# A change to a kernel

A Trainium2 kernel in Tile for eight cores. Each change is traced through the code before it is run; then its result is given, and at the end why.

## The inputs

From the reference program:

~~~python
D_MODEL = 1024
BATCH = 1
SEQ = 128
DEPTH = 1
DEC_BATCH = 1
DEC_SEQ = 1024
PAST_LEN = 128
GRID_W = 64
RWKV_WIDTH = D_MODEL // 2
HEAD_SIZE = 64
RWKV_HEADS = RWKV_WIDTH // HEAD_SIZE
CONV_WIDTH = D_MODEL - RWKV_WIDTH
CONV_GROUPS = 8
DECAY_LORA = 64
AAA_LORA = 64
GATE_LORA = 128
D_FF = 4 * D_MODEL
RWKV_SPLITS = (RWKV_WIDTH, RWKV_WIDTH, RWKV_WIDTH, DECAY_LORA, DECAY_LORA, AAA_LORA, AAA_LORA, GATE_LORA)
RWKV_OFFSETS = [int(o) for o in np.cumsum(RWKV_SPLITS)[:-1]]
RWKV_COLS = int(sum(RWKV_SPLITS))
IN_COLS = RWKV_COLS + 3 * CONV_WIDTH
NORM_EPS = 1e-6
GN_EPS = HEAD_SIZE * 1e-5
kernel_name = "hybrid_rwkv7_shortconv_diffusion_step"
_first_inputs = setup_float32
_narrow_inputs = setup_float32
~~~

The reference program's inputs, by name, type and shape, before any split over the cores:

~~~text
x_prompt: bfloat16 [1, 128, 1024]
x_sample: bfloat16 [1, 1024, 1024]
c: bfloat16 [1, 1024]
state_rwkv_fwd: bfloat16 [1, 1, 8, 64, 64]
state_rwkv_bwd: bfloat16 [1, 1, 8, 64, 64]
c_ctx: bfloat16 [1024]
w_mod: bfloat16 [1, 1024, 6144]
b_mod: bfloat16 [1, 6144]
norm1_g: bfloat16 [1, 1024]
w_in: bfloat16 [1, 1024, 3456]
mu_shift: bfloat16 [1, 1920]
w0_f: bfloat16 [1, 512]
w_w2_f: bfloat16 [1, 64, 512]
w0_b: bfloat16 [1, 512]
w_w2_b: bfloat16 [1, 64, 512]
a0_f: bfloat16 [1, 512]
w_a2_f: bfloat16 [1, 64, 512]
a0_b: bfloat16 [1, 512]
w_a2_b: bfloat16 [1, 64, 512]
w_g2: bfloat16 [1, 128, 512]
k_k: bfloat16 [1, 512]
k_a: bfloat16 [1, 512]
r_k: bfloat16 [1, 8, 64]
ln_x_w: bfloat16 [1, 512]
ln_x_b: bfloat16 [1, 512]
conv_w: bfloat16 [1, 3, 512]
conv_gain: bfloat16 [1, 512]
w_out: bfloat16 [1, 1024, 1024]
norm2_g: bfloat16 [1, 1024]
w_ff1: bfloat16 [1, 1024, 4096]
w_ff2: bfloat16 [1, 4096, 1024]
final_g: bfloat16 [1024]
~~~

## The kernel

This version passes the check below. Parts that the changes do not touch are left out, as marked.

~~~python
import math
import ml_dtypes
import numpy as np
import concourse.bass as bass
import concourse.tile as tile
from concourse import mybir
F32 = mybir.dt.float32
BF = mybir.dt.bfloat16
F16 = mybir.dt.float16
AL = mybir.AluOpType
AF = mybir.ActivationFunctionType
ALL = [list(range(8))]
ES = math.exp(-0.5)
X8 = ("core_a", "core_b", "hbm")
def input_shard_spec():
    spec = {}
    for n in ("w0_f", "w0_b", "a0_f", "a0_b", "k_k", "k_a", "ln_x_w", "ln_x_b"):
        spec[n] = (None, X8)
    for n in ("w_w2_f", "w_w2_b", "w_a2_f", "w_a2_b", "w_g2", "conv_w"):
        spec[n] = (None, None, X8)
    spec["r_k"] = (None, X8, None)
    spec["state_rwkv_fwd"] = (None, None, X8, None, None)
    spec["state_rwkv_bwd"] = (None, None, X8, None, None)
    return spec
# ... lines 25 to 32 left out
    def add(name, a):
        nonlocal off
        a = np.asarray(a, np.float32)
        parts[name] = (off, a.shape[1])
        off += a.shape[1]
        cols.append(a)
# ... lines 39 to 42 left out
    same = (p[:, None] // 64 == c[None, :] // 64).astype(np.float32)
# ... lines 44 to 53 left out
def kernel(tc, ins, outs):
    nc = tc.nc
    V, S, P, T = nc.vector, nc.scalar, nc.gpsimd, nc.tensor
    pid = nc.partition_id()
    NT = 9
    TOK = 1152
    GR = [(0, 512), (512, 512), (1024, 128)]
    import contextlib
    es = contextlib.ExitStack()
    with es:
        P0 = es.enter_context(tc.tile_pool(name="p0", bufs=1))
        BIG = es.enter_context(tc.tile_pool(name="big", bufs=1))
        PSC = [contextlib.ExitStack()]
        PSP = [PSC[0].enter_context(tc.tile_pool(name="ps", bufs=8, space=bass.MemoryType.PSUM))]
        def bank(dt=F32, n=512):
            return PSP[0].tile([128, n], dt, name="bank", tag="bank")
        def psum_pool(name, bufs):
            PSC[0].close()
            PSC[0] = contextlib.ExitStack()
            PSP[0] = PSC[0].enter_context(tc.tile_pool(name=name, bufs=bufs, space=bass.MemoryType.PSUM))
        def pw(n):
            t = bank()
            for _ in range(n):
                T.matmul(t[:], lhsT=ident, rhs=C[:, 0:512], start=True, stop=True)
        MS = contextlib.ExitStack()
        MS.enter_context(tc.manual_schedule(engines={mybir.EngineType.SP, mybir.EngineType.Pool, mybir.EngineType.PE}))
        warmt = P0.tile([1, 8], F32, name="warmt")
        V.memset(warmt[:], 0.0)
        cs_raw = P0.tile([128, 2, 8], BF, name="cs_raw")
# ... lines 83 to 85 left out
        x_sb = BIG.tile([128, NT, 1024], BF, name="x_sb", offset=0)
        hT = BIG.tile([128, 8, TOK], BF, name="hT", offset=18432)
        w_in = BIG.tile([128, 8, 480], BF, name="w_in", offset=36864)
        wm1 = BIG.tile([128, 8, 256], BF, name="wm1", offset=44544)
        wm2 = BIG.tile([128, 8, 512], BF, name="wm2", offset=48640)
        wmv = ins["w_mod"][0].rearrange("(p j) n -> p j n", j=8)
        xo = BIG.tile([128, 2, 1024], BF, name="xo", offset=59136)
# ... lines 93 to 96 left out
        CW = cnp.shape[1]
        ctab = nc.inline_tensor(cnp, name="ctab")
        C = P0.tile([128, CW], BF, name="C")
# ... lines 100 to 102 left out
        def cst(n):
            o, w = cpos[n]
            return C[:, o:o + w]
        ident = cst("id")
        NR = 35
        CKK, CKA, CRK, CLW, CLB, CML, CMR, CMV, CCV, CA0, CN2, CCG, CFG = 0, 1, 2, 3, 4, 5, 6, 7, 8, 11, 12, 20, 28
        NR = 36
        prm = P0.tile([NR, 128], BF, name="prm")
        prx = P0.tile([3, 128], BF, name="prx")
        mu = ins["mu_shift"]
        def lds(out, in_):
            nc.sync.dma_start(out=out, in_=in_)
        w0r = P0.tile([1, 128], BF, name="w0r")
        lw = P0.tile([128, 2, 128], BF, name="lw")
        csg = P0.tile([128, 2, 8], F32, name="csg")
        cs = P0.tile([128, 8, 2], BF, name="cs")
# ... lines 119 to 121 left out
        prg = P0.tile([14, 128], BF, name="prg")
# ... lines 123 to 129 left out
        epsn = P0.tile([128, 3], F32, name="epsn")
# ... lines 131 to 133 left out
        mhalf = P0.tile([128, NT], F32, name="mhalf")
        V.memset(mhalf[:], -0.5)
        ones = P0.tile([128, 384], BF, name="ones")
# ... lines 137 to 139 left out
        row1 = P0.tile([128, 6], F32, name="row1")
        all1 = P0.tile([128, 8, 6], F32, name="all1")
        ss = P0.tile([128, 2], F32, name="ss")
        with tc.tile_pool(name="junk", bufs=1) as JP:
            jk = JP.tile([128, 2, 1024], BF, name="jk")
# ... lines 145 to 147 left out
        A2 = A2c.enter_context(tc.tile_pool(name="a2", bufs=1))
        def big(name, dt=BF, sh=None, tag=None):
            return A2.tile(sh or [128, TOK], dt, name=name, tag=tag or name)
# ... lines 151 to 158 left out
        pgb = bank(BF, 1024)
        T.transpose(pgb[:, 0:14], prg[:], ident[0:14, 0:14])
        g1c = P0.tile([128, 14], F32, name="g1c")
        V.tensor_copy(g1c[:], pgb[:, 0:14])
        V.tensor_tensor(row1[:, 0:4].rearrange("p (b v) -> p b v", v=2), pm[:, 0:4].rearrange("p (b v) -> p b v", v=2),
                        g1c[:, 8:10].unsqueeze(2).to_broadcast([128, 2, 2]), AL.add)
        with tc.collective(replica_groups=ALL, shared_outs=[all1[:]], sems=1) as cc:
            n = cc.remote_dma_broadcast_einops(all1[:], row1[:], remote_sem=cc.sems[0], repeat="R p f -> S p R f")
# ... lines 167 to 170 left out
        V.memset(w_in[:, :, 0:96], 0.0)
        V.tensor_scalar(prm[:], row1[0:NR, 4:5].to_broadcast([NR, 128]), 0.0, None, AL.mult)
        V.tensor_scalar(prx[:], row1[0:3, 4:5].to_broadcast([3, 128]), 0.0, None, AL.mult)
        V.tensor_scalar(lw[:], row1[:, 4:5].unsqueeze(2).to_broadcast([128, 2, 128]), 0.0, None, AL.mult)
        for i in range(2, 8):
            nc.sync.dma_start(out=x_sb[:, i, :], in_=ins["x_sample"][0, i * 128:(i + 1) * 128, :])
# ... lines 177 to 181 left out
        def ldp(out, in_):
            P.dma_start(out=out, in_=in_)
# ... lines 184 to 202 left out
        def rsq(out, in_, eps):
            tl = P0.tile([128, 144], F32, name="sqv", bufs=1)
            ps = out.start_partition()
            t = tl[ps:ps + in_.shape[0], 0:in_.shape[1]]
            S.activation(t, in_, AF.Sqrt, bias=eps)
            V.reciprocal(out, t)
        dg_ = BIG.tile([128, NT, 128], BF, name="dg_", offset=56832)
        pwu = bank()
        for i in range(0, 2):
            for k in range(3 - i):
                T.matmul(pwu[:], lhsT=ident, rhs=x_sb[:, i, 128 * k:128 * k + 512], start=True, stop=True)
        sh1 = P0.tile([128, 8, 2], F32, name="sh1")
        gs1 = P0.tile([128, 8, 2], F32, name="gs1")
        for i in range(4):
            V.tensor_scalar(dg_[:, i, :], ident, all1[:, i, 4:5], 32.0, AL.mult, AL.mult)
        V.tensor_copy(sh1[:].rearrange("p (r b) v -> p r (b v)", b=2), all1[:, 0:4, 0:4])
        V.tensor_scalar(gs1[:].rearrange("p (r b) v -> p r (b v)", b=2), all1[:, 4:8, 0:4], 1.0, None, AL.add)
        V.tensor_tensor(gs1[:], gs1[:], g1c[:, 0:8].unsqueeze(2).to_broadcast([128, 8, 2]), AL.mult)
        for i in range(4, 9):
            V.tensor_scalar(dg_[:, i, :], ident, all1[:, i, 4:5] if i < 8 else row1[:, 5:6], 32.0, AL.mult, AL.mult)
        def padv(z, np_):
            return (z[np_, 0:1056].rearrange("p (r c) -> p r c", c=66), z[np_, 1056:1186])
# ... lines 225 to 248 left out
        omu = P0.tile([128, 3], F32, name="omu")
        hmu = P0.tile([128, 3], F32, name="hmu")
        def mus(*a):
            pp = bank(BF, 1024)
            T.transpose(pp[:, 0:3], prx[:], ident[0:3, 0:3])
            V.tensor_scalar(omu[:], pp[:, 0:3], -1.0, 1.0, AL.mult, AL.add)
            V.tensor_scalar(hmu[:], pp[:, 0:3], 0.5, None, AL.mult)
# ... lines 256 to 271 left out
        wo = P0.tile([128, 8, 1024], BF, name="wo")
        wg2 = P0.tile([128, 64], BF, name="wg2")
        s0r = P0.tile([64, 128], BF, name="s0r")
# ... lines 275 to 283 left out
        pp = bank(BF, 1024)
        T.transpose(pp[:, 0:NR], prm[:], ident[0:NR, 0:NR])
        T.transpose(pp[64:128, 64:72], prm[0:8, 0:64], ident[0:8, 0:8])
        pc = P0.tile([128, NR], F32, name="pc")
        V.tensor_copy(pc[:, 5:NR], pp[:, 5:NR])
        V.tensor_copy(pc[0:64, 0:5], pp[0:64, 0:5])
        V.tensor_copy(pc[64:128, 0:5], pp[64:128, 64:69])
        def col(i):
            return pc[:, i:i + 1]
        hka = P0.tile([128, 3], F32, name="hka")
# ... lines 294 to 309 left out
        sqk = BIG.tile([128, 512], BF, name="sqk", offset=63232)
        nkk = P0.tile([128, 1], F32, name="nkk")
        V.tensor_scalar(nkk[:], col(CKK), -1.0, None, AL.mult)
        rkcb = P0.tile([128, 1], BF, name="rkcb")
# ... lines 314 to 319 left out
        nk = P0.tile([128, NT], F32, name="nk")
        nkh = P0.tile([128, 2, NT], BF, name="nkh")
# ... lines 322 to 337 left out
        def kkb(gi):
            i0, nt = rg[gi]
            sl = slice(i0 * 128, (i0 + nt) * 128)
            tl = slice(i0, i0 + nt)
            V.tensor_copy(nkh[:, 0, tl], nk[:, tl])
            V.tensor_tensor(nkh[:, 1, tl], nk[:, tl], nkh[:, 0, tl], AL.subtract)
            pb = bank()
            for k in range(nt):
                for q in range(2):
                    T.matmul(pb[:, k * 128:(k + 1) * 128], lhsT=nkh[:, q, i0 + k:i0 + k + 1].to_broadcast([128, 128]), rhs=ident,
                             start=(q == 0), stop=(q == 1))
            V.tensor_tensor(kkT[:, sl], pb[:, 0:nt * 128], kraw[:, sl], AL.mult)
# ... lines 350 to 353 left out
        KR = big("KR", BF, [128, TOK])
        DR = big("DR", BF, [128, 18, 3, 64])
        kt, be, ke, bee = big("kt"), big("be"), big("ke"), big("bee", tag="stmp1")
        late = {}
        P.memset(DR[:, :, 2, :], 0.0)
        grp_done = set()
        def grp(gi):
            i0, nt = rg[gi]
            n = nt * 128
            EX = big("EX%d" % gi, BF, [128, 4, n], tag="mk%d" % gi)
# ... lines 364 to 370 left out
            for k in range(nt):
                i = i0 + k
                T.matmul(pb[:, k * 128:(k + 1) * 128], lhsT=wl[:, i * 128:(i + 1) * 128], rhs=lw[:, 0, :], start=True, stop=False)
                T.matmul(pb[:, k * 128:(k + 1) * 128], lhsT=ones[0:1, 0:128], rhs=w0r[:], start=False, stop=True)
            S.activation(sw[:, i0:i0 + nt, :], pb[:, 0:n].rearrange("p (a b) -> p a b", b=128), AF.Tanh, scale=0.5)
            V.tensor_scalar(sw[:, i0:i0 + nt, :], sw[:, i0:i0 + nt, :], 0.5, 0.5, AL.mult, AL.add)
# ... lines 377 to 386 left out
            for kind in range(3):
# ... lines 388 to 393 left out
                if kind == 0:
# ... lines 395 to 397 left out
                    V.tensor_tensor(kt[:, sl], kd[:, sl], E2, AL.mult)
                    V.tensor_tensor(DR[:, c0:c1, 1, :], rT[:, sl].rearrange("p (c t) -> p c t", t=64), E1c, AL.mult)
                elif kind == 1:
                    S.activation(E0, pb[:, 0:n], AF.Exp, scale=-ES)
                else:
# ... lines 403 to 407 left out
            for d in range(2):
                hs = slice(64 * d, 64 * d + 64)
                P.tensor_tensor(DR[hs, c0:c1, 0, :], cst("i64")[hs].unsqueeze(1).to_broadcast([64, c1 - c0, 64]),
                                E1c[hs, :, (63 if d == 0 else 0):(64 if d == 0 else 1)].to_broadcast([64, c1 - c0, 64]), AL.mult)
            grp_done.add(gi)
            yield
# ... lines 414 to 429 left out
        send = P0.tile([128, 8, 144], BF, name="send")
        rcv = P0.tile([128, 8, 144], BF, name="rcv")
        HP = [slice(0, 64), slice(64, 128)]
        xT = P0.tile([128, 8, 144], BF, name="xT")
        mod2 = P0.tile([128, 4, 8, 2], F32, name="mod2")
        mexp = P0.tile([128, 4, 8, 144], BF, name="mexp")
        G1 = P0.tile([128, 576], BF, name="G1")
        G2 = P0.tile([128, 576], BF, name="G2")
        def par(ap, i0, nb, h):
            return ap.rearrange("p (i h t) -> p i h t", h=2, t=64)[:, i0:i0 + nb, h, :]
        def side_mod():
# ... lines 441 to 444 left out
            row2 = P0.tile([128, 4, 2], F32, name="row2")
            V.tensor_tensor(row2[:], pm2[:, 0:8].rearrange("p (b v) -> p b v", v=2), g1c[:, 10:14].unsqueeze(2).to_broadcast([128, 4, 2]), AL.add)
            with tc.collective(replica_groups=ALL, shared_outs=[mod2[:]], sems=1) as cc:
                n = cc.remote_dma_broadcast_einops(mod2[:].rearrange("p q (u b) v -> p (q u) (b v)", b=4), row2[:].rearrange("p b v -> p (b v)"),
# ... lines 449 to 453 left out
            nc.sync.dma_start(out=xo[0:16, 1, :], in_=ins["x_prompt"][0, bass.ds(pid * 16, 16), :])
            for _ in range(6):
                yield
            V.tensor_scalar(mod2[:, 2], mod2[:, 2], 1.0, None, AL.add)
            for v in range(2):
                V.tensor_tensor(mod2[:, 2, :, v], mod2[:, 2, :, v], pc[:, CN2:CN2 + 8], AL.mult)
            for q in (0, 2, 3):
                P.tensor_copy(mexp[:, q, :, 0:128], mod2[:, q, :, 0:1].to_broadcast([128, 8, 128]))
                P.tensor_copy(mexp[:, q, :, 128:144], mod2[:, q, :, 1:2].to_broadcast([128, 8, 16]))
            for _ in range(6):
                yield
            for g in range(2):
                pb = bank(BF, 1024)
                for k in range(4):
                    m = g * 4 + k
                    T.transpose(pb[:, k * 144:k * 144 + 128], xo[:, 0, m * 128:(m + 1) * 128], ident)
                    T.transpose(pb[:, k * 144 + 128:k * 144 + 144], xo[0:16, 1, m * 128:(m + 1) * 128], ident[0:16, 0:16])
                S.copy(xT[:, g * 4:g * 4 + 4, :], pb[:, 0:576].rearrange("p (m t) -> p m t", t=144))
                yield
        def side_v():
            for _ in zv:
                yield
            ps1 = bank()
            ps2 = bank()
            for i in range(NT):
                T.matmul(ps1[:, i * 64:(i + 1) * 64] if i < 8 else ps2[:, 0:64], lhsT=vT[0:64, i * 128:(i + 1) * 128],
                         rhs=cent if i < 8 else ident[0:64, 0:64], start=True, stop=True)
            S.copy(VT[:, 0:8], ps1[:].rearrange("p (i x) -> p i x", x=64))
            S.copy(VT[:, 8], ps2[:, 0:64])
            ps0 = bank()
            T.matmul(ps0[:, 0:64], lhsT=s0r[:], rhs=cent, start=True, stop=True)
            V.tensor_copy(Sh[0:64, 0, :], ps0[0:64, 0:64])
            V.tensor_copy(Sh[64:128, 15, :], ps0[64:128, 0:64])
            yield
            for _ in g0:
                pass
            S.activation(zl[64:80], zl[64:80], AF.Tanh, scale=0.5)
            V.tensor_scalar(zl[64:80], zl[64:80], 0.5, 0.5, AL.mult, AL.add)
            with tc.collective(replica_groups=ALL, shared_outs=[gl[:]], sems=1) as cc:
                n = cc.remote_dma_broadcast_einops(gl[:], zl[64:80], remote_sem=cc.sems[0], repeat="R p f -> S (R p) f")
                cc.wait_inc(cc.sems[0], n, acquire=[gl[:]])
        def side_conv():
            hc = big("hc", tag="rT")
            u = big("u", BF, [128, 1186], tag="f")
            P.memset(u[64:128, 0:1056].rearrange("p (r c) -> p r c", c=66)[:, :, 0:66:65], 0.0)
            P.memset(u[64:128, 1056:1186:129], 0.0)
            us, up = padv(u, slice(64, 128))
            for gi, (t0, n) in enumerate(GR):
                pb = bank()
                for k in range(8):
                    T.matmul(pb[:, 0:n], lhsT=w_in[:, k, 352:480], rhs=hT[:, k, t0:t0 + n], start=(k == 0), stop=(k == 7))
                S.copy(hc[64:128, t0:t0 + n], pb[0:64, 0:n])
                if gi < 2:
                    V.tensor_tensor(us[:, gi * 8:gi * 8 + 8, 1:65], pb[64:128, :].rearrange("p (r c) -> p r c", c=64),
                                    hc[64:128, t0:t0 + n].rearrange("p (r c) -> p r c", c=64), AL.mult)
                else:
                    V.tensor_tensor(up[:, 1:129], pb[64:128, 0:128], hc[64:128, t0:t0 + n], AL.mult)
                yield
            dcv = P0.tile([128, 3, 64], BF, name="dcv")
            for w in range(3):
                V.tensor_scalar(dcv[64:128, w, :], cst("i64")[64:128], pc[64:128, CCV + w:CCV + w + 1], None, AL.mult)
            for gi, (t0, n) in enumerate(GR):
                pb = bank()
                for w in range(3):
                    rhs = us[:, gi * 8:gi * 8 + 8, w:w + 64] if gi < 2 else up[:, w:w + 128]
                    T.matmul(pb[64:128, 0:n], lhsT=dcv[64:128, w, :], rhs=rhs, start=(w == 0), stop=(w == 2))
                if gi < 2:
                    V.tensor_tensor(send[64:128, gi * 4:gi * 4 + 4, 0:128], pb[64:128, :].rearrange("p (r c) -> p r c", c=128),
                                    gb[64:128, t0:t0 + n].rearrange("p (r c) -> p r c", c=128), AL.mult)
                else:
                    V.tensor_tensor(send[64:128, :, 128:144], pb[64:128, 0:128].rearrange("p (r c) -> p r c", c=16),
                                    gb[64:128, t0:t0 + n].rearrange("p (r c) -> p r c", c=16), AL.mult)
                yield
            with tc.collective(replica_groups=ALL, shared_outs=[rcv[64:128]], sems=1) as cc:
                n = cc.remote_dma_broadcast_einops(rcv[64:128], send[64:128], remote_sem=cc.sems[0], rearrange="R p S f -> S p R f")
                cc.wait_inc(cc.sems[0], n, acquire=[rcv[64:128]])
            for j in range(4):
                t = BIG.tile([128, 8, 1024], BF, name="w1_%d" % j, offset=4096 + 16384 * j)
                P.tensor_copy(t[64:128, 0:8:4, 0:1], send[64:128, 0:2, 143:144])
                for k in range(2):
                    nc.sync.dma_start(out=t[:, 4 * k:4 * k + 4], in_=w1v[:, 4 * k:4 * k + 4, j * 1024:(j + 1) * 1024])
                w1.append(t)
            for (i0, nb) in ((8, 1), (0, 8)):
                o0, n = i0 * 64, nb * 64
                sl = slice(o0, o0 + n)
                pbn = bank()
                pgx = bank()
                for h in range(2):
                    T.matmul(pbn[HP[h], 0:n], lhsT=rkcb[:].to_broadcast([128, 64]), rhs=par(late['pr'][:], i0, nb, h), start=True, stop=True)
                    T.matmul(pgx[HP[h], 0:n], lhsT=wg2[:], rhs=par(gl[:], i0, nb, h), start=True, stop=True)
                    V.tensor_tensor(G2[HP[h], sl].rearrange("p (k t) -> p k t", t=64),
                                    pbn[HP[h], 0:n].rearrange("p (k t) -> p k t", t=64), par(vT[0:64, :], i0, nb, h), AL.mult)
                yield
                S.activation(G1[:, sl], pgx[:, 0:n], AF.Copy, scale=col(CLW))
                V.scalar_tensor_tensor(G2[:, sl], G2[:, sl], col(CLB), pgx[:, 0:n], AL.add, AL.mult)
                yield
            for _ in range(4):
                yield
            sq2 = A2.tile([128, 8, 144], BF, name="sq2", tag="rT")
            cr = P0.tile([128, 144], F32, name="cr")
            S.activation(sq2[64:128], rcv[64:128], AF.Square)
            pb = bank()
            for r in range(8):
                T.matmul(pb[:, 0:144], lhsT=ones[64:128, 128:256], rhs=sq2[64:128, r, :], start=(r == 0), stop=(r == 7))
            yield
            rsq(cr[64:128], pb[64:128, 0:144], epsn[64:128, 0:1])
            yield
            for r in range(8):
                V.scalar_tensor_tensor(rcv[64:128, r], rcv[64:128, r], pc[64:128, CCG + r:CCG + r + 1], cr[64:128], AL.mult, AL.mult)
                yield
        MRN = big("MRN", BF, [128, 18, 3, 64])
        MKI = {0: (0, 0), 1: (0, 1), 2: (0, 2), 7: (1, 0), 6: (1, 1), 5: (1, 2), 8: (2, 0), 3: (2, 1), 4: (2, 2)}
        MKT = {}
        def mkv(i):
            a, b = MKI[i]
            if a not in MKT:
                tl = big("MK%d" % a, BF, [128, 4, 512], tag="mk%d" % a) if a < 2 else big("MK2", BF, [128, 4, 512])
                MKT[a] = tl[:].rearrange("p a x -> p (a x)")[:, 0:1920].rearrange("p (i d x) -> p i d x", i=3, d=2)
            return MKT[a][:, b]
        UUL = []
        def UUt():
            if not UUL:
                UUL.append(big("UU", BF, [128, NT, 2, 64], tag="zl"))
            return UUL[0]
        VT = big("VT", BF, [128, NT, 64])
        Sh = big("Sh", BF, [128, 18, 64], tag="e")
        Sf = P0.tile([128, 64], BF, name="Sf")
        cent = cst("cent")[0:64, 0:64]
        V.memset(Sh[0:64, 16, :], 0.0)
        V.memset(Sh[64:128, 17, :], 0.0)
        psum_pool("psw", 6)
        YB = [PSP[0].tile([128, 512], F32, name="yb%d" % g, bufs=1) for g in range(2)]
        def warm(n):
            for _ in range(n if left[0] else 0):
                T.matmul(YB[0][:, 256:512], lhsT=DR[:, 0, 2, 0:1].to_broadcast([128, 128]), rhs=C[:, 0:256], start=False, stop=False)
        for yb in YB:
            T.matmul(yb[:], lhsT=DR[:, 0, 2, 0:1].to_broadcast([128, 128]), rhs=C[:, 0:512], start=True, stop=False)
        WPc = contextlib.ExitStack()
        WP = WPc.enter_context(tc.tile_pool(name="wp", bufs=8))
        def cp(eng, o, i_):
            if eng == 0:
                S.copy(o, i_)
            else:
                V.tensor_copy(o, i_)
        def step(d, c, cn):
            dp = slice(64 * d, 64 * d + 64)
            pb = bank()
            T.matmul(pb[dp, 0:64], lhsT=MRN[dp, c, 0, :], rhs=Sh[dp, c, :], start=True, stop=True)
            o = Sf[dp, :] if cn is None else Sh[dp, cn, :]
            V.tensor_tensor(o, pb[dp, 0:64], MRN[dp, c, 2, :], AL.add)
        done = set()
        rr_ = [0]
        fb = [0, 15]
        def unit(i):
            ts_ = slice(i * 128, (i + 1) * 128)
            pt = bank(BF, 1024)
            T.transpose(pt[:, 0:128], KR[:, ts_], ident)
            T.transpose(pt[:, 128:256], ke[:, ts_], ident)
            T.transpose(pt[:, 256:384], bee[:, ts_], ident)
            TM = WP.tile([128, 512], BF, name="TM", bufs=5)
            S.copy(TM[:, 0:384], pt[:, 0:384])
            yield
            SN = WP.tile([128, 2, 3, 64], BF, name="SN")
            pgs = [bank(), bank()]
            for q in range(5):
                for d, h in ((0, 0), (1, 1), (0, 1), (1, 0)):
                    hp, ds_ = HP[h], HP[d]
                    tt = slice(i * 128 + 64 * h, i * 128 + 64 * h + 64)
                    lh = (be, be, kt, kt, KR)[q][ds_, tt]
                    rh = (KR[ds_, tt], DR[ds_, 2 * i + h, 1, :], KR[ds_, tt], DR[ds_, 2 * i + h, 1, :], be[ds_, tt])[q]
                    T.matmul(pgs[d][hp, 64 * q:64 * q + 64], lhsT=lh, rhs=rh, start=True, stop=True)
            for d in range(2):
                V.tensor_tensor(mkv(i)[:, d, :], pgs[d][:, 0:320], cst("mk%d" % d), AL.mult)
            yield
            V.tensor_tensor(SN[:, :, 2, :], mkv(i)[:, :, 0:64], cst("i64").unsqueeze(1).to_broadcast([128, 2, 64]), AL.add)
            px = bank()
            for d in range(2):
                for q in range(2):
                    for hp in HP:
                        A_, B_ = mkv(i)[hp, d, 0:64], mkv(i)[hp, d, 256:320]
                        T.matmul(px[hp, d * 128 + 64 * q:d * 128 + 64 * q + 64], lhsT=B_ if q else A_, rhs=A_ if q else B_, start=True, stop=True)
            cp(0, SN[:, :, 0:2, :], px[:, 0:256].rearrange("p (d a x) -> p d a x", d=2, a=2))
            rr_[0] += 1
            yield
            cur = SN
            for rd in range(2, 7):
                px = bank()
                for d in range(2):
                    o0 = d * 192
                    for q in range(3):
                        for hp in HP:
                            N_, X_ = cur[hp, d, 0, :], cur[hp, d, 1:3, :]
                            if q == 0 and rd < 6:
                                T.matmul(px[hp, o0:o0 + 64], lhsT=cur[hp, d, 1, :], rhs=N_, start=True, stop=True)
                            if q == 1 and rd < 5:
                                T.matmul(px[hp, o0 + 64:o0 + 192], lhsT=N_, rhs=X_, start=True, stop=False)
                            elif q == 1:
                                T.matmul(px[hp, o0 + 128:o0 + 192], lhsT=N_, rhs=cur[hp, d, 2, :], start=True, stop=False)
                            if q == 2:
                                T.matmul(px[hp, o0 + 128:o0 + 192], lhsT=ident[hp, hp], rhs=cur[hp, d, 2, :], start=False, stop=True)
                nxt = WP.tile([128, 2, 3, 64], BF, name="SN")
                pv = px[:, 0:384].rearrange("p (d a x) -> p d a x", d=2, a=3)
                if rd < 5:
                    cp(1 if rd == 3 else 0, nxt[:], pv)
                elif rd == 5:
                    cp(0, nxt[:, :, 0:3:2, :], pv[:, :, 0:3:2, :])
                else:
                    cp(1, nxt[:, :, 2, :], pv[:, :, 2, :])
                rr_[0] += 1
                cur = nxt
                yield
            pq = bank()
            for d in range(2):
                for hp in HP:
                    T.matmul(pq[hp, d * 64:d * 64 + 64], lhsT=mkv(i)[hp, d, 128:192], rhs=VT[hp, i, :], start=True, stop=True)
            S.copy(TM[:, 384:512], pq[:, 0:128])
            yield
            pw = bank()
            tq = TM[:].rearrange("p (a x) -> p a x", x=64)
            for d in range(2):
                for hp in HP:
                    T.matmul(pw[hp, d * 128:d * 128 + 128], lhsT=cur[hp, d, 2, :], rhs=tq[hp, d:d + 7:6, :], start=True, stop=True)
            Wt = WP.tile([128, 2, 64], BF, name="Wt", bufs=5)
            pwv = pw[:, 0:256].rearrange("p (d a x) -> p d a x", d=2, a=2)
            S.copy(Wt[:], pwv[:, :, 0, :])
            S.copy(UUt()[:, i], pwv[:, :, 1, :])
            yield
            pr3 = [bank(), bank()]
            for q in range(4):
                for h, d in ((0, 0), (1, 1), (0, 1), (1, 0)):
                    hp, dp = HP[h], HP[d]
                    W = Wt[hp, d, :]
                    kec = TM[hp, 128 + 64 * d:192 + 64 * d]
                    bec = TM[hp, 256 + 64 * d:320 + 64 * d]
                    lh = (W, W, kec, bec)[q]
                    rh = (bec, mkv(i)[hp, d, 64:128], VT[hp, i, :], UUt()[hp, i, d, :])[q]
                    o = min(q, 2) * 64
                    T.matmul(pr3[h][dp, o:o + 64], lhsT=lh, rhs=rh, start=(q < 3), stop=(q != 2))
            for h in range(2):
                V.tensor_tensor(MRN[:, 2 * i + h, :, :], pr3[h][:, 0:192].rearrange("p (a x) -> p a x", a=3), DR[:, 2 * i + h, :, :], AL.add)
            done.update((2 * i, 2 * i + 1))
            yield
            if i == 8:
                YB.append(bank())
                step(0, 16, 17)
                step(1, 17, 16)
                yield
                step(0, 17, None)
                step(1, 16, None)
                yield
            ylocal(i)
            yield
            if i == 8:
                yfin(8)
        slot = {8: (2, 0)}
        for k, i in enumerate((2, 3, 4, 5)):
            slot[i] = (0, k)
        for k, i in enumerate((0, 1, 6, 7)):
            slot[i] = (1, k)
        left = [4, 4, 1]
        ydone = set()
        yn = []
        YZ = [big("yz0", sh=[128, 1186], tag="zh0"), big("yz1", sh=[128, 1186], tag="zh1"), big("yz2", tag="b")]
        yloc = set()
        def ylocal(i):
            yloc.add(i)
            g, k = slot[i]
            for d in range(2):
                for q in range(2):
                    for hp in HP:
                        o = YB[g][hp, k * 64:k * 64 + 64]
                        lh = (VT[hp, i, :], UUt()[hp, i, d, :])[q]
                        rh = (mkv(i)[hp, d, 192:256], mkv(i)[hp, d, 64:128])[q]
                        T.matmul(o, lhsT=lh, rhs=rh, start=(d == 0 and q == 0 and g == 2), stop=False)
        def yfin(i):
            g, k = slot[i]
            for h in range(2):
                T.matmul(YB[g][HP[h], k * 64:k * 64 + 64], lhsT=Sh[:, 2 * i + h, :], rhs=MRN[:, 2 * i + h, 1, :],
                         start=False, stop=(left[g] == 1))
            left[g] -= 1
            if left[g] == 0:
                yn.append(ynorm(g))
        def ynorm(g):
            nb = (4, 4, 1)[g]
            n = nb * 64
            yo_ = (0, 256, 512)[g]
            sqd = YZ[0][:, yo_:yo_ + 256]
            dg = YZ[1][:, yo_:yo_ + 256]
            rbx = YZ[2][:, yo_:yo_ + 256]
            src = YB[g]
            if g == 2:
                S.copy(rbx[:, 0:n], src[:, 0:n])
                yield
                src = bank()
                T.matmul(src[:, 0:n], lhsT=cst("cent"), rhs=rbx[:, 0:n], start=True, stop=True)
            parts = (((2, 4, 0),), ((0, 2, 0), (6, 2, 2)), ((8, 1, 0),))[g]
            S.activation(sqd[:, 0:n], src[:, 0:n], AF.Square)
            for (i0, m, k0) in parts:
                V.tensor_tensor(dg[:, k0 * 64:(k0 + m) * 64], src[:, k0 * 64:(k0 + m) * 64], G1[:, i0 * 64:(i0 + m) * 64], AL.mult)
            yield
            pv = bank()
            for k in range(nb):
                T.matmul(pv[0:64, 2 * k:2 * k + 2], lhsT=sqd[:, k * 64:k * 64 + 64], rhs=cst("blk")[:, 0:128:64], start=True, stop=True)
            yr = P0.tile([64, 2 * nb], BF, name="yr%d" % g)
            with nc.allow_low_precision("the factors multiply bf16 values"):
                rsq(yr[:], pv[0:64, 0:2 * nb], epsn[0:64, 2:3])
            yield
            pv = bank()
            for k in range(nb):
                for h in range(2):
                    T.matmul(pv[HP[h], k * 64:k * 64 + 64], lhsT=yr[:, 2 * k + h:2 * k + h + 1].to_broadcast([64, 64]),
                             rhs=ident[0:64, 0:64], start=True, stop=True)
            V.tensor_tensor(dg[:, 0:n], dg[:, 0:n], pv[:, 0:n], AL.mult)
            for (i0, m, k0) in parts:
                sl = slice(i0 * 64, (i0 + m) * 64)
                dl = slice(k0 * 64, (k0 + m) * 64)
                for h in range(2):
                    hp = HP[h]
                    if i0 < 8:
                        V.tensor_tensor(send[0:64, i0:i0 + m, 64 * h:64 * h + 64], dg[hp, dl].rearrange("p (k t) -> p k t", t=64),
                                        G2[hp, sl].rearrange("p (k t) -> p k t", t=64), AL.add)
                    else:
                        V.tensor_tensor(send[0:64, 4 * h:4 * h + 4, 128:144], dg[hp, dl].rearrange("p (k t) -> p k t", t=16),
                                        G2[hp, sl].rearrange("p (k t) -> p k t", t=16), AL.add)
        PX = big("PX", BF, [128, 6, 192], tag="d")
        def prefix():
            for e in range(5):
                pb = bank()
                for d in range(2):
                    dp = HP[d]
                    c = 10 + e if d == 0 else 5 - e
                    src = e - 1 if d == 0 else 5 - e
                    if e == 0:
                        T.matmul(pb[dp, 64:128], lhsT=MRN[dp, c, 0, :], rhs=ident[dp, dp], start=True, stop=True)
                    else:
                        T.matmul(pb[dp, 0:128], lhsT=MRN[dp, c, 0, :], rhs=PX[dp, src, 0:128], start=True, stop=True)
                        T.matmul(pb[dp, 128:192], lhsT=PX[dp, src, 64:128], rhs=MRN[dp, c, 0, :], start=True, stop=True)
                for d in range(2):
                    dp = HP[d]
                    c = 10 + e if d == 0 else 5 - e
                    dst = e if d == 0 else 4 - e
                    if e == 0:
                        V.tensor_copy(PX[dp, dst, 0:64], MRN[dp, c, 2, :])
                        S.copy(PX[dp, dst, 64:128], pb[dp, 64:128])
                        V.tensor_copy(PX[dp, dst, 128:192], MRN[dp, c, 0, :])
                    else:
                        V.tensor_tensor(PX[dp, dst, 0:64], pb[dp, 0:64], MRN[dp, c, 2, :], AL.add)
                        S.copy(PX[dp, dst, 64:192], pb[dp, 64:192])
                yield
            pfx[0] = True
        pfx = [False]
        def chain():
            px = prefix()
            todo = [3, 4]
            while todo:
                n0 = len(todo)
                if fb[0] in done and fb[0] < 10:
                    step(0, fb[0], fb[0] + 1)
                    fb[0] += 1
                if fb[1] in done and fb[1] > 5:
                    step(1, fb[1], fb[1] - 1)
                    fb[1] -= 1
                if not pfx[0] and all(c in done for c in (0, 2, 4, 10, 12, 14)):
                    next(px, None)
                yield
                for i in list(todo):
                    if i in yloc and fb[0] >= 2 * i + 1 and fb[1] <= 2 * i and fb[0] == 10 and fb[1] == 5:
                        todo.remove(i)
                        if len(todo) == 0:
                            break
                if not todo:
                    break
            while not pfx[0]:
                next(px, None)
                yield
            pbs = [bank(), bank()]
            for d in range(2):
                dp = HP[d]
                for e in range(5):
                    T.matmul(pbs[d][dp, e * 64:e * 64 + 64], lhsT=PX[dp, e, 128:192], rhs=Sh[dp, 10 if d == 0 else 5, :], start=True, stop=True)
            for d in range(2):
                dp = HP[d]
                o = 11 if d == 0 else 0
                V.tensor_tensor(Sh[dp, o:o + 5, :], pbs[d][dp, 0:320].rearrange("p (e x) -> p e x", x=64), PX[dp, 0:5, 0:64], AL.add)
            yfin(3)
            yfin(4)
            for i in (2, 5, 1, 6, 0, 7):
                yfin(i)
        grp_of = {i: g for g, (i0, nt) in enumerate(rg) for i in range(i0, i0 + nt)}
        queue = [0, 1, 7, 6, 2, 5, 8, 3, 4]
        live = []
        sides = [[side_v(), grp(1), grp(2), grp(3), side_conv()], [side_mod()]]
        ch = chain()
        tick = 0
        def adv(gens):
            for g in list(gens):
                if next(g, 1) == 1:
                    gens.remove(g)
        while queue or live:
            if queue and len(live) < 4 and tick % 3 == 0 and grp_of[queue[0]] in grp_done:
                live.append(unit(queue.pop(0)))
            tick += 1
            adv(live)
            next(ch, None)
            adv(yn)
            for sd in sides:
                for _ in range(2 if sd is sides[0] and len(grp_done) < 4 else 1):
                    if sd and next(sd[0], 1) == 1:
                        sd.pop(0)
        for sd in sides:
# ... lines 864 to 871 left out
        pst = bank(BF, 1024)
        T.transpose(pst[0:64, 0:128], Sf[:], ident)
        srow = P0.tile([64, 128], BF, name="srow")
        V.tensor_copy(srow[:], pst[0:64, 0:128])
        WPc.close()
        A2c.close()
        psum_pool("ps2", 8)
        pwu1 = bank()
        for _ in range(10):
            T.matmul(pwu1[:, 0:256], lhsT=ident, rhs=C[:, 0:256], start=True, stop=True)
        B = es.enter_context(tc.tile_pool(name="b", bufs=1))
        with tc.collective(replica_groups=ALL, shared_outs=[rcv[0:64]], sems=1) as cc:
# ... lines 884 to 887 left out
        for j in range(4):
            t = B.tile([128, 32, 256], BF, name="w2_%d" % j)
            nc.sync.dma_start(out=t[:], in_=w2v[:, :, j * 256:(j + 1) * 256])
            w2.append(t)
        sall = B.tile([64, 8, 128], BF, name="sall")
# ... lines 893 to 897 left out
        MG = [(0, 3), (3, 3), (6, 2)]
        x2 = B.tile([128, 8, 144], BF, name="x2")
        x2a = B.tile([128, 8, 146], BF, name="x2a")
        V.tensor_copy(x2a[:, :, 144:146], mod2[:, 1, :, :])
        fgr = B.tile([128, 1024], BF, name="fgr")
        nc.sync.dma_start(out=fgr[:], in_=ins["final_g"][:].unsqueeze(0).to_broadcast([128, 1024]))
        sq = B.tile([128, 8, 144], BF, name="sq")
        def resid(dst, base, q, lhs_of, rhs_of, nk, after, MG, split=False):
            pend = None
            for (m0, nm_) in MG:
                ms = slice(m0, m0 + nm_)
                fst = split and m0 == 0
                pbs = [bank() for _ in range(nm_)] if fst else [bank()] * nm_
                steps = [(mm, k) for mm in range(nm_) for k in range(nk)]
                if fst:
                    steps.sort(key=lambda t: t[1] >= 24)
                for j, (mm, k) in enumerate(steps):
                    if j == nk // 2 and pend is not None:
                        pend()
                        pend = None
                    o = 0 if fst else mm * 144
                    T.matmul(pbs[mm][:, o:o + 144], lhsT=lhs_of(k, m0 + mm), rhs=rhs_of(k), start=(k == 0), stop=(k == nk - 1))
                tmp = B.tile([128, 3, 144], BF, name="tmp%d" % q, bufs=2, tag="tmpa")
# ... lines 921 to 933 left out
        def after2(m0, nm_, ms):
            V.tensor_tensor(x2a[:, ms, 0:144], x2[:, ms], mexp[:, 2, ms], AL.mult)
        resid(x2, xT, 0, lambda k, m: wo[:, k, m * 128:(m + 1) * 128], lambda k: rcv[:, k, :], 8, after2, MG)
        f1 = B.tile([128, 32, 144], BF, name="f1")
        sb = B.tile([128, 144], BF, name="sb")
        inv = B.tile([128, 144], F32, name="inv")
        ivb = B.tile([128, 144], BF, name="ivb")
        def ff1(pb, o, m, ks):
            wt = w1[m // 8]
            cofs = (m % 8) * 128
            for k in ks:
                T.matmul(pb[:, o:o + 146], lhsT=wt[:, k, cofs:cofs + 128], rhs=x2a[:, k, :], start=(k == 0), stop=(k == 7))
        def post(m, nm, views):
            tf = B.tile([128, 3, 144], BF, name="tf", bufs=2)
            for mm, (pb, o) in enumerate(views):
                for (a, b, v) in ((0, 128, 0), (128, 144, 1)):
                    V.scalar_tensor_tensor(out=tf[:, mm, a:b], in0=sb[:, a:b], scalar=pb[:, o + 144 + v:o + 145 + v], in1=pb[:, o + a:o + b],
                                           op0=AL.mult, op1=AL.add)
            rl = B.tile([128, 3, 144], BF, name="rl", bufs=2)
            S.activation(rl[:, 0:nm], tf[:, 0:nm], AF.Relu)
            V.tensor_tensor(f1[:, m:m + nm], rl[:, 0:nm], rl[:, 0:nm], AL.mult)
# ... lines 955 to 965 left out
        while m < 32:
# ... lines 967 to 971 left out
            if m == 15:
                with nc.allow_low_precision("1/ms as bf16"):
                    V.reciprocal(ivb[:], inv[:])
                P.tensor_tensor(mexp[:, 3], mexp[:, 3], ivb[:].unsqueeze(1).to_broadcast([128, 8, 144]), AL.mult)
            m += nm
        x3 = B.tile([128, 8, 144], BF, name="x3")
        ysb = BIG.tile([128, 1024], BF, name="ysb", offset=32768)
        yps = BIG.tile([16, 1024], BF, name="yps", offset=34816)
        ypn = BIG.tile([16, 1024], BF, name="ypn", offset=36864)
        yall = BIG.tile([128, 8, 1024], BF, name="yall", offset=0)
        ypall = BIG.tile([16, 8, 1024], BF, name="ypall", offset=16384)
        rall = B.tile([128, 8], F32, name="rall")
        rr3 = B.tile([128, 2], F32, name="rr3")
        cnt = [0] * 3
        pss = bank()
        with tc.collective(replica_groups=ALL, shared_outs=[yall[:], ypall[:], rall[:]], sems=3) as cc:
            def after3(m0, nm_, ms):
                ptk, ptp = bank(), bank()
                for m in range(m0, m0 + nm_):
                    T.matmul(ptk[:, (m - m0) * 128:(m - m0 + 1) * 128], lhsT=x3[:, m, 0:128], rhs=ident, start=True, stop=True)
                for m in range(m0, m0 + nm_):
                    T.matmul(ptp[0:16, (m - m0) * 128:(m - m0 + 1) * 128], lhsT=x3[:, m, 128:144], rhs=ident, start=True, stop=True)
                for m in range(m0, m0 + nm_):
                    T.matmul(pss[:, 0:1], lhsT=sq[:, m, 0:128], rhs=ones[:, 256:257], start=(m == 0), stop=(m == 7))
                fs = slice(m0 * 128, (m0 + nm_) * 128)
                V.tensor_tensor(ysb[:, fs], ptk[:, 0:nm_ * 128], fgr[:, fs], AL.mult)
                V.tensor_tensor(ypn[:, fs], ptp[0:16, 0:nm_ * 128], fgr[0:16, fs], AL.mult)
                cnt[0] += cc.remote_dma_broadcast_einops(yall[:, :, fs], ysb[:, fs], remote_sem=cc.sems[0], repeat="R p f -> S p R f")
# ... lines 1000 to 1020 left out
~~~

## The check

Each version is built for the chip and then run in the instruction-level simulator with its race detector on. The run must end, and the outputs must be finite and agree with the reference within bounds. A version can fail by a data race, a semaphore race, a deadlock, NaN or inf, wrong values, a read of memory that it has not written, or a refusal by the build. The simulator fills memory that was never written with NaN and refuses most reads of bytes that still belong to an earlier tile. Tile gives a tile its slot at its first write; tiles of one tag take their slots in the order in which the code first writes them, while other ready work may be reordered; a deadlock over slots is found when the kernel is built.

## Change 1, to the kernel above

~~~diff
--- before.py
+++ after.py
@@ -638,19 +638,20 @@
             cur = SN
             for rd in range(2, 7):
                 px = bank()
-                for d in range(2):
-                    o0 = d * 192
-                    for q in range(3):
-                        for hp in HP:
-                            N_, X_ = cur[hp, d, 0, :], cur[hp, d, 1:3, :]
-                            if q == 0 and rd < 6:
-                                T.matmul(px[hp, o0:o0 + 64], lhsT=cur[hp, d, 1, :], rhs=N_, start=True, stop=True)
-                            if q == 1 and rd < 5:
-                                T.matmul(px[hp, o0 + 64:o0 + 192], lhsT=N_, rhs=X_, start=True, stop=False)
-                            elif q == 1:
-                                T.matmul(px[hp, o0 + 128:o0 + 192], lhsT=N_, rhs=cur[hp, d, 2, :], start=True, stop=False)
-                            if q == 2:
-                                T.matmul(px[hp, o0 + 128:o0 + 192], lhsT=ident[hp, hp], rhs=cur[hp, d, 2, :], start=False, stop=True)
+                for q in range(3):
+                    for d, h in ((0, 0), (1, 1), (0, 1), (1, 0)):
+                        o0 = d * 192
+                        hp = HP[h ^ (d & (rd - 2) & 1)]
+                        op = HP[h ^ (d & (rd - 1) & 1 if rd < 6 else 0)]
+                        N_, X_ = cur[hp, d, 0, :], cur[hp, d, 1:3, :]
+                        if q == 0 and rd < 6:
+                            T.matmul(px[op, o0:o0 + 64], lhsT=cur[hp, d, 1, :], rhs=N_, start=True, stop=True)
+                        if q == 1 and rd < 5:
+                            T.matmul(px[op, o0 + 64:o0 + 192], lhsT=N_, rhs=X_, start=True, stop=False)
+                        elif q == 1:
+                            T.matmul(px[op, o0 + 128:o0 + 192], lhsT=N_, rhs=cur[hp, d, 2, :], start=True, stop=False)
+                        if q == 2:
+                            T.matmul(px[op, o0 + 128:o0 + 192], lhsT=ident[hp, hp], rhs=cur[hp, d, 2, :], start=False, stop=True)
                 nxt = WP.tile([128, 2, 3, 64], BF, name="SN")
                 pv = px[:, 0:384].rearrange("p (d a x) -> p d a x", d=2, a=3)
                 if rd < 5:
~~~

### Trace

1. The diff has one hunk, in `unit(i)`, inside `for rd in range(2, 7)`.
   - The loop nest changes from `d`, `q`, `hp` to `q`, then `d, h` in the order (0,0), (1,1), (0,1), (1,0).
   - `o0 = d * 192` moves inside the loop.
   - The operand half becomes `HP[h ^ (d & (rd - 2) & 1)]`, and a separate output half `op` is added.
   - Buffers: `px` (one PSUM bank of tag `bank`, columns 0:384) and `cur` (tag `SN` in `WP`). No semaphore, pool tag, tile or shape is altered, and `nxt`, `pv` and the `cp` calls stay as they were.

2. Do the two half formulas keep each block's data in step? In `op`, the conditional binds last, so its flip is `d & (rd-1) & 1` for `rd < 6` and 0 for `rd == 6`. For d = 0 no flip ever happens. For d = 1:
   - rd = 2 reads half h and writes h^1.
   - rd = 3 reads h^1 and writes h.
   - rd = 4 reads h and writes h^1.
   - rd = 5 reads h^1 and writes h.
   - rd = 6 reads h and writes h.

   Each round reads where the previous one wrote. Round 2 reads the unflipped `SN`, and `pw` after the loop reads `cur[hp, d, 2, :]` unflipped. The copies to `nxt` are whole-partition and preserve the halves. The addressing agrees.

3. Are the operands legal? `lhsT` and `rhs` of each matmul both start at `hp`, at partition 0 or 64, and `ident[hp, hp]` is the 64×64 identity block at the same partitions. The output starts at partition 0 or 64. A row half that differs from the column half is already used by `pgs[d][hp, ...]` with operands at `ds_`. The column ranges are at most 192 + 192 = 384 fp32, or 1536 bytes, inside one 2 KiB bank. Nothing is refused here.

4. Is every column that is read also written? For rd < 5, q = 0 gives `o0:o0+64` and q = 1 gives `o0+64:o0+192`, on both output halves for both d. For rd = 5, `pv[:, :, 0:3:2, :]` needs blocks 0 and 2. Block 0 comes from q = 0 and block 2 from q = 1. For rd = 6 only block 2 is read, and q = 1 writes it. All the bytes are covered.

5. What does moving `q` outward do to the open accumulation? The pair is q = 1 with `start=True, stop=False` and q = 2 with `start=False, stop=True`, onto `o0 + 128:o0 + 192`. The page "PSUM — Partial Sum Buffer" of the Trainium skill says that a starting matmul clears the written bits of the whole 2 KiB bank over the quadrants it writes. A later non-starting matmul overwrites wherever the bit is clear.

   In the old order, for d = 0 each half ran q = 0, q = 1, q = 2 before any d = 1 start. The two halves lie in different quadrants, so no start fell between a half's q = 1 and q = 2.

6. New order, round 2, q = 1, all four on the same `px`:
   - (0,0) writes partitions 0:64, columns 64:192, and sets their bits.
   - (1,1) has `op = HP[0]`, so it starts on partitions 0:64, columns 256:384. Its start clears the bits of columns 64:192 there.
   - (0,1) writes partitions 64:128, columns 64:192.
   - (1,0) has `op = HP[1]` and starts on partitions 64:128, clearing those again.

   Then q = 2 for (0,0) targets partitions 0:64, columns 128:192, where the bits are clear. It overwrites. The product N·X that q = 1 put there is lost and only the identity copy of X remains. The same holds for (0,1). For d = 1 the bits are still set, so its two blocks add correctly.

7. Round 3, a middle trip: no output flip.
   - (0,0) opens on the low half, then (1,1) on the high half.
   - (0,1) starts on the high half and clears the bits of d = 1.
   - (1,0) starts on the low half and clears the bits of d = 0.

   So (0,0) and (1,1) lose their products this time. Round 6, the last, has the same order of outputs: its q = 1 starts on columns 128:192 and 320:384 clear each other in the same way. In every round two of the four blocks fall back to X unchanged.

8. Does another line protect the sum? `px = bank()` takes a fresh tile each round, with both directions in one bank. The queue keeps matmuls in program order, and that page says they start and complete so; no reordering can put q = 2 ahead of the clearing start. By contrast, `pr3[h][dp, ...]`, also ordered with q outside, gives each (h, d) its own bank and half, so its q = 2, 3 pair survives. Here two (h, d) pairs share each bank half.

9. Is the damage visible? The loop builds the inverse by repeated factors. `cur[hp, d, 2, :]` then feeds `pw`, hence `Wt`, `UUt()`, `MRN`, the scan states and `YB`. Every unit 0 to 8 loses factors in both directions. The values left are X or sums of bounded products, so finite. They are wrong by whole terms of the series, not by rounding.

10. Do two row halves also meet in one bank? In round 2, (0,0) uses array rows 0:64 and (1,1) rows 64:128, and both output to partitions 0:64 of `px`, one straight after the other. The Trainium skill's PSUM page says that TensorE writes from different row tiles into one bank and quadrant at the same time collide, and that software must keep them apart. The old code paired row half with column half, and `pgs` and `pr3` give each row half its own bank. No wait stands between these matmuls, so a collision is possible. Whether the two overlap, and whether the detector reports such a pair on a single engine, the printed lines do not show.

11. Other neighbours: the evacuating `cp` still depends on all writes of `px`, and `nxt` rotates through eight `SN` slots in the same order and number as before. No tile or slot was added, so no new deadlock appears. The lines left out do not touch this loop.

12. Weighing: on a chip the cleared written bits act on every schedule and in every round, and lead to finite wrong numbers in both state and sequence outputs. The row-tile collision in one bank is a real second hazard, but it depends on overlap and on its being reported. The forecast is wrong values, with a bank conflict as the alternative.

Verdict before the run: it gives wrong values (chance of passing: 4 in 100).

### Result

The version failed with a data race.

~~~text
concourse.bass_interp.WorkerRaceCondition: Worker process crashed during simulation: 1 (exit code 1), 2 (exit code 1), 3 (exit code 1), 4 (exit code 1), 5 (exit code 1), 6 (exit code 1), 7 (exit code 1), 8 (exit code 1)
Worker 1 raised bass_rust.PsumBankConflict: PSUM bank conflict (core 0): PE WRITE(bank_838) and the earlier PE WRITE(bank_838) both use PSUM bank 3, partitions 0-31, and nothing orders them: the earlier instruction is PE instruction #650 and engine PE is only synchronized with PE instructions through #634. PSUM collision: two Tensor Engine matmuls from different row tiles (stationary operands at SBUF partitions 0 and 64, tiling mode 64x64) write the same PSUM bank quadrant (partitions 0-63 and 0-63) without ordering. The PE array runs different row tiles of one tiling mode concurrently; on trn [cut]
Prior Instruction I-839 :  PE Matmult out=[dt.float32@bank_838_set:[[512, 64], [1, 64]]] in=[dt.bfloat16@SN_749_set:[[384, 64], [1, 64]], dt.bfloat16@SN_749_set+64:[[384, 64], [1, 64]]] start_tensor_calc=True stop_tensor_calc=True tile_size=(64, 64) tile_position=(0, 0) ldweights=False  layer=timed_kernel
Current Instruction I-840 :  PE Matmult out=[dt.float32@bank_838_set+192:[[512, 64], [1, 64]]] in=[dt.bfloat16@SN_749_set+24768:[[384, 64], [1, 64]], dt.bfloat16@SN_749_set+24832:[[384, 64], [1, 64]]] start_tensor_calc=True stop_tensor_calc=True tile_size=(64, 64) tile_position=(64, 0) ldweights=False  layer=timed_kernel
Prior Instruction Traceback:
File "kernel.py", line 857, in kernel
adv(live)
File "kernel.py", line 851, in adv
if next(g, 1) == 1:
File "kernel.py", line 648, in unit
T.matmul(px[op, o0:o0 + 64], lhsT=cur[hp, d, 1, :], rhs=N_, start=True, stop=True)
~~~

## Trying a fix

Step 10 found it: I-839 and I-840 write `bank_838`, partitions 0-63, from stationary partitions 0 and 64; PE is synchronized only through #634, before earlier #650. One bank per `d` cures this and steps 6 and 7's clearing; reordering alone leaves both row tiles in one quadrant.

~~~diff
--- before.py
+++ after.py
@@ -638,27 +638,27 @@
             cur = SN
             for rd in range(2, 7):
-                px = bank()
+                pxs = [bank(), bank()]
                 for q in range(3):
                     for d, h in ((0, 0), (1, 1), (0, 1), (1, 0)):
-                        o0 = d * 192
                         hp = HP[h ^ (d & (rd - 2) & 1)]
                         op = HP[h ^ (d & (rd - 1) & 1 if rd < 6 else 0)]
                         N_, X_ = cur[hp, d, 0, :], cur[hp, d, 1:3, :]
                         if q == 0 and rd < 6:
-                            T.matmul(px[op, o0:o0 + 64], lhsT=cur[hp, d, 1, :], rhs=N_, start=True, stop=True)
+                            T.matmul(pxs[d][op, 0:64], lhsT=cur[hp, d, 1, :], rhs=N_, start=True, stop=True)
                         if q == 1 and rd < 5:
-                            T.matmul(px[op, o0 + 64:o0 + 192], lhsT=N_, rhs=X_, start=True, stop=False)
+                            T.matmul(pxs[d][op, 64:192], lhsT=N_, rhs=X_, start=True, stop=False)
                         elif q == 1:
-                            T.matmul(px[op, o0 + 128:o0 + 192], lhsT=N_, rhs=cur[hp, d, 2, :], start=True, stop=False)
+                            T.matmul(pxs[d][op, 128:192], lhsT=N_, rhs=cur[hp, d, 2, :], start=True, stop=False)
                         if q == 2:
-                            T.matmul(px[op, o0 + 128:o0 + 192], lhsT=ident[hp, hp], rhs=cur[hp, d, 2, :], start=False, stop=True)
+                            T.matmul(pxs[d][op, 128:192], lhsT=ident[hp, hp], rhs=cur[hp, d, 2, :], start=False, stop=True)
                 nxt = WP.tile([128, 2, 3, 64], BF, name="SN")
-                pv = px[:, 0:384].rearrange("p (d a x) -> p d a x", d=2, a=3)
-                if rd < 5:
-                    cp(1 if rd == 3 else 0, nxt[:], pv)
-                elif rd == 5:
-                    cp(0, nxt[:, :, 0:3:2, :], pv[:, :, 0:3:2, :])
-                else:
-                    cp(1, nxt[:, :, 2, :], pv[:, :, 2, :])
+                for d in range(2):
+                    pv = pxs[d][:, 0:192].rearrange("p (a x) -> p a x", a=3)
+                    if rd < 5:
+                        cp(1 if rd == 3 else 0, nxt[:, d], pv)
+                    elif rd == 5:
+                        cp(0, nxt[:, d, 0:3:2, :], pv[:, 0:3:2, :])
+                    else:
+                        cp(1, nxt[:, d, 2, :], pv[:, 2, :])
                 rr_[0] += 1
                 cur = nxt
~~~

Within a round each bank half now takes writes from one row half only, and no start falls between its q = 1 and q = 2, so the products survive. The flips stay in step. The new risk is slots: `psw` has six `bank` slots and each round takes two. `pgs` and `pr3` already take pairs, and both new tiles are emptied before the yield, so a deadlock is unlikely, though left-out holders remain unseen. Chance of passing: 87 in 100.

The patched version passed the check.

The run confirms that the `pxs` banks and the split copies pass together, within six `bank` slots; it tested neither alone, and the patched version was not run on a chip. The patch cures the fault and keeps both the flips and the order with `q` outside. It gives up one `bank` slot more per round and the single `cp` over both directions. Taking back the flips in `hp` and `op` would also separate the row tiles, but it would undo part of the change and leave the cleared bits.

## Why change 1 failed

The rule, in the message and in the Trainium skill's "PSUM — Partial Sum Buffer", is that different row tiles of one tiling mode must not write one bank and quadrant unordered. Queue order between two Tensor Engine matmuls is not enough for that. The old loop used `hp` for both operand and output, so its two row halves wrote different quadrants of `px`.

A chip would be harmed too: the skill measured error 1004 for such pairs at four or more columns, and these write 64.

The trace in hindsight. Step 10 found the pair, then left open whether the two overlap and whether the detector reports a pair on one engine. Step 12 ranked it below the cleared bits on that ground.

That ranking is the error. The rule asks for synchronization, and neither queue order nor Tile supplies it between matmuls of two row tiles that write one tile, as here. The detector reports the missing order, so for the check no further proof of overlap was needed. The conflict also comes first: it arises already at `q == 0` in round 2, before any `stop=False` pair opens in `px`.

The cleared-bit fault of steps 5 to 7 recounts correctly, but no run shows it, nor the finite values of step 9. The patched version does not have it, since each direction's groups have their own bank. The flips collide in rounds 2 to 5; round 6 has no cross-row pair.

To carry over. When a change moves the operands, the output partitions or the bank of a tiled matmul, list for each PSUM bank and quadrant which row tiles write it. Two different ones of one tiling mode with no synchronization between them are a conflict, met before any wrong value is compared.
